# A change to a kernel

A Trainium2 kernel in raw Bass. Each change is traced through the code before it is run; then its result is given, and at the end why.

## The inputs

From the reference program:

~~~python
D_MODEL = 1024
BATCH = 1
SEQ = 1024
DEPTH = 2
DEC_BATCH = 8
DEC_SEQ = 1
PAST_LEN = 8192
PAGE_SIZE = 128
N_MIXERS = 2
N_S5_LAYERS = (DEPTH + 1) // 2
N_CONV_LAYERS = DEPTH // 2
S5_WIDTH = D_MODEL
S5_GROUP_CH = 16
S5_GROUPS = S5_WIDTH // S5_GROUP_CH
S5_STATE = 64
D_CONV = D_MODEL
CONV_W = 3
D_FF = 2816
ALPHA = (2.0 * DEPTH) ** 0.25
BETA = (8.0 * DEPTH) ** -0.25
LN_EPS = 1e-5
kernel_name = "hybrid_s5_shortconv_convffn_decode_step"
~~~

The reference program's inputs, by name, type and shape:

~~~text
x_prompt: float32 [1, 1024, 1024]
x_sample: float32 [8, 1, 1024]
c_prompt: float32 [1, 1024]
c_sample: float32 [8, 1024]
state_s5_re: float32 [1, 8, 64, 64]
state_s5_im: float32 [1, 8, 64, 64]
state_conv: float32 [1, 8, 2, 1024]
state_ffn: float32 [2, 8, 2, 5632]
w_ada: float32 [1024, 12288]
b_ada: float32 [12288]
s5_w_in: float32 [1, 1024, 1024]
s5_lam_re: float32 [1, 64, 64]
s5_lam_im: float32 [1, 64, 64]
s5_log_dt: float32 [1, 64]
s5_b_re: float32 [1, 64, 64, 16]
s5_b_im: float32 [1, 64, 64, 16]
s5_c_re: float32 [1, 64, 16, 64]
s5_c_im: float32 [1, 64, 16, 64]
s5_d: float32 [1, 1024]
s5_w_glu: float32 [1, 1024, 2048]
sc_w_in: float32 [1, 1024, 3072]
sc_conv_w: float32 [1, 3, 1024]
sc_w_out: float32 [1, 1024, 1024]
ffn_w_up: float32 [2, 1024, 5632]
ffn_conv_w: float32 [2, 3, 5632]
ffn_conv_b: float32 [2, 5632]
ffn_w_down: float32 [2, 2816, 1024]
ln_g: float32 [2, 2, 1024]
ln_b: float32 [2, 2, 1024]
~~~

## The kernel

This version passes the check below. Parts that the changes do not touch are left out, as marked.

~~~python
import math
from contextlib import ExitStack
import numpy as np
import concourse.bass as bass
from concourse import mybir
F32 = mybir.dt.float32
F32R = mybir.dt.float32r
I32 = mybir.dt.int32
ALU = mybir.AluOpType
ACT = mybir.ActivationFunctionType
D = 1024
KC = 8
SEQ = 1024
NS = 8
NT = SEQ + NS
TH = NT // 3
PT2 = SEQ - 2 * TH
# ... lines 18 to 29 left out
GC = 16
P = 64
NP_ = G // 2
L = 8
NCH = SEQ // L
ALPHA = 4.0 ** 0.25
EPS = 1e-5
ADA0 = 16
NG = (96 - ADA0) // 2
G_U = sum(P_STEP)
G_SCAN = (2, 2, 2, 2, 2, 1, 1)
U_S5, U_GLU, U_UP, U_SC = 8, 16, 4, 6
NUP = U_S5 + U_GLU + 4 * FC + 24
NU = U_S5 + U_GLU + 2 * (FC * 2 + FC) + 8 * 3 + 8
UP_GLU = U_S5
UP_F0 = UP_GLU + U_GLU
UP_SC = UP_F0 + 2 * FC
UP_F1 = UP_SC + 24
N_GLU = U_S5
N_F0 = N_GLU + U_GLU
N_SC = N_F0 + 3 * FC
N_F1 = N_SC + 32
# ... lines 52 to 59 stand in the diff
KPH = 9
def bc(ap, shape):
    return ap.to_broadcast(shape)
def trunk_kernel(nc, xT, cT, wada, bada, wstream, lam, bT, cS, dT, h0T, ident, stack, eye16, pmask, lnp,
                 cwf, cwc, stf, stc, yT, sfin, ssm, fb, fs1, cb, cs1):
    ctx = ExitStack()
    with ctx:
        def sem(name):
            return ctx.enter_context(nc.semaphore(name))
        def sb(name, shape, dt=F32, stack=ctx):
            return stack.enter_context(nc.sbuf_tensor(name, shape, dt))
        pack_dram = nc.dram_tensor("s5_pack", (KC, 128, PK), F32, kind="Internal").ap()
        k0_dram = nc.dram_tensor("s5_k0", (KC, 128, 128), F32, kind="Internal").ap()
        HH = sb("HH", [128, KC, NT], F32R)
        ex = ExitStack()
        XRAW = sb("XRAW", [128, KC, NT], F32, ex)
        ex.close()
        HL = sb("HL", [128, KC, NT], F32R)
        RAW = sb("RAW", [128, 2, 1024])
        ew = ExitStack()
        AW = sb("AW", [128, 8, 1024], F32, ew)
        ew.close()
        WH = sb("WH", [128, 4, 1024], F32R)
        WL = sb("WL", [128, 4, 1024], F32R)
        MOD = sb("MOD", [128, 96, 9])
# ... lines 85 to 89 left out
        LC = sb("LC", [128, 4, KC])
# ... lines 91 to 95 left out
        BADA = sb("BADA", [128, 96], F32, early)
# ... lines 97 to 101 left out
        UALL = sb("UALL", [128, KC, NT], F32, early)
# ... lines 103 to 124 left out
        XS = XRAW[:, :, SEQ:NT]
# ... lines 126 to 147 left out
        X = sb("X", [128, KC, NT])
        eh = ExitStack()
        LN0 = sb("LN0", [128, KC + 4, TH], F32, eh)
        GL0 = sb("GL0", [128, 4 * NT], F32, eh)
        ROWS2 = GL0[:, 2 * NT:4 * NT]
        eh.close()
        GH = sb("GH", [128, 4, NT], F32R)
        GL = sb("GL", [128, 4, NT], F32R)
        ROWS = sb("ROWS", [128, 4, NT + 2])
# ... lines 157 to 160 left out
        SMP = sb("SMP", [128, 2, KC, NS])
        PS = sb("PS", [128, 2, TH])
        U0, U1 = ROWS[:, 0, :], ROWS[:, 1, :]
        T0, T1 = ROWS[:, 2, 0:NT], ROWS[:, 3, 0:NT]
# ... lines 165 to 173 left out
        V0, V1 = ROWS[:, 0, 0:NT], ROWS[:, 1, 0:NT]
        second = LN0[:, :, :].rearrange("p k t -> p (k t)")
        CROWS = ((T0, U0, T1, U1), (second[:, 2 * NT:3 * NT], ROWS2[:, 0:2 + SEQ],
                                    second[:, 3 * NT:4 * NT], ROWS2[:, NT:NT + 2 + SEQ]))
        HF = XRAW
# ... lines 179 to 208 left out
        s_low = sem("first_low_half_ready")
        s_h = sem("h_ready")
# ... lines 211 to 243 left out
        s_yt = sem("y_gelu_taken")
        s_yb = sem("y_back_done")
        s_yf = sem("y_back_taken")
        s_hhy = sem("y_hi_written")
        s_ysd = sem("sample_y_summed")
        s_ysg = sem("sample_y_gelu")
        s_hl = sem("y_split")
        s_xl = sem("x_reloaded")
        s_late = sem("late_constants_loaded")
        s_row = sem("rows_used")
        s_conv = sem("gate_conv_ready")
        s_gelu = sem("gelu_ready")
        s_prod = sem("product_ready")
        s_ghi = sem("product_hi_written")
        s_g2 = sem("hidden_chunk_ready")
        s_xr = sem("residual_ready")
        s_part = sem("partial_sums_done")
        s_pev = sem("partial_sums_in_sbuf")
        s_mean = sem("mean_done")
        s_cent = sem("half_centered")
        s_sq = sem("half_squares_ready")
        s_var = sem("variance_done")
        s_sd = sem("inverse_deviation_ready")
# ... lines 267 to 272 stand in the diff
        s_y4 = sem("output_chunk_of_gpsimd_ready")
        s_st = sem("state_loaded")
        s_out = sem("outputs_stored")
        s_fout = sem("ffn_state_stored")
        N_CST, N_CST2 = 4, 9
        block = ctx.enter_context(nc.Block())
        @block.sync
        def _(sp):
            sp.dma_start(SC[:, :, :], cT).then_inc(s_c, 16)
            for dst, src in ((LAM[:, :, :], lam), (BADA[:, :], bada), (IDN[:, :], ident), (STK[:, :], stack)):
                sp.dma_start(dst, src).then_inc(s_cst, 16)
            for p in range(4):
                for f, u in ((2 * p, 2 * p), (2 * p + 1, 8 + 2 * p)):
                    sp.dma_start(FIRST[f], wada[u:u + 2, :, :].rearrange("a p n -> p a n")).then_inc(s_first[f], 16)
                for k in range(2 * p, 2 * p + 2):
                    sp.dma_start(XRAW[:, k, :], xT[:, k, :]).then_inc(s_xin[k], 16)
                if p == 2:
                    for i in range(2):
                        sp.dma_start(BR[:, i], bT[i]).then_inc(s_br, 16)
                if p < 2:
                    sp.dma_start(RAW[:, p, :], wstream[S_ORD[p], :, :]).then_inc(s_raw[p], 16)
            for dst, src in ((LNP[:, :, :, :], lnp),
                             (CR[:, 0], cS[0]), (CR[:, 1], cS[1]),
# ... lines 296 to 385 left out
            sp.dma_start(X[:, :, :], xT).then_inc(s_xl, 16)
# ... lines 387 to 399 left out
            for t, s in ((0, s_y2), (1, s_y4)):
                sp.wait_ge(s, KC)
                sp.dma_start(yT[:, :, TH * t:TH * (t + 1)], X[:, :, TH * t:TH * (t + 1)]).then_inc(s_out, 16)
            for k, waits in ((0, ((s_y2, KC + 2),)), (2, ((s_y2, KC + 3), (s_y4, KC + 1))),
# ... lines 404 to 406 left out
                sp.dma_start(yT[:, k:k + 2, 2 * TH:NT], X[:, k:k + 2, 2 * TH:NT]).then_inc(s_out, 16)
            sp.wait_ge(s_out, 16 * 12)
        @block.gpsimd
        def _(pool):
# ... lines 411 to 414 left out
            def split_unit(n, slot):
                pool.wait_ge(s_raw[slot % 2], 8 * (n - slot % 2) + 16)
                pool.tensor_tensor(WH[:, slot, :], RAW[:, slot % 2, :], bc(ZERO[:, :], [128, 1024]), ALU.add).then_inc(s_hi, 1)
                pool.wait_ge(s_hi, n + 1)
                pool.tensor_tensor(WL[:, slot, :], RAW[:, slot % 2, :], WH[:, slot, :].bitcast(F32), ALU.subtract)\
                    .then_inc(s_unit, 1)
            def low_unit(n, slot):
                pool.wait_ge(s_raw[slot % 2], 8 * (n - slot % 2) + 16)
                pool.wait_ge(s_hi, n + 1)
                pool.tensor_tensor(WL[:, slot, :], RAW[:, slot % 2, :], WH[:, slot, :].bitcast(F32), ALU.subtract)\
                    .then_inc(s_unit, 1)
            def samples(p):
                ks = slice(2 * p, 2 * p + 2)
                hs, xs = CB[:, ks, 0:NS], XRAW[:, ks, SEQ:NT]
# ... lines 429 to 431 left out
                pool.tensor_tensor(hs, xs, MOD[:, 8 + 2 * p:10 + 2 * p, 1:9], ALU.mult)
                pool.drain()
                pool.tensor_tensor(hs, hs, xs, ALU.add)
                pool.drain()
                pool.tensor_tensor(hs, hs, MOD[:, ks, 1:9], ALU.add)
                pool.drain()
                pool.tensor_tensor(HH[:, ks, SEQ:NT], hs, bc(ZERO[:, :].unsqueeze(2), [128, 2, NS]), ALU.add)
                pool.drain()
                pool.tensor_tensor(HL[:, ks, SEQ:NT], hs, HH[:, ks, SEQ:NT].bitcast(F32), ALU.subtract).then_inc(s_xsmp, 1)
            def product(out, a, b, v):
                pool.tensor_tensor(v[0], a[0], b[0], ALU.mult)
                pool.tensor_tensor(v[1], a[1], b[1], ALU.mult)
                pool.tensor_tensor(v[2], a[0], b[1], ALU.mult)
                pool.tensor_tensor(v[3], a[1], b[0], ALU.mult)
                pool.drain()
                pool.tensor_tensor(out[0], v[0], v[1], ALU.subtract)
                m = pool.tensor_tensor(out[1], v[2], v[3], ALU.add)
# ... lines 449 to 456 left out
            def factors(t, lv0, levels):
# ... lines 458 to 460 left out
                for lv in range(levels):
# ... lines 462 to 464 left out
                    last = product([t[:, pl, :, m:2 * m] for pl in range(2)], [t[:, pl, :, 0:m] for pl in range(2)], u, v)
                return last
# ... lines 467 to 505 left out
                    ups_(ups)
                    seq[0:4] = [(s_up, 3 * up + 9 + i) for i in range(4)]
                    for g in range(1, groups):
                        ups_(ups)
                        seq.extend([(s_down, dn + 24 * g + 8 * (g == groups - 1))] * 2)
                    seq.extend([(s_down, dn + 24 * groups)] * 2)
                    return seq
                out += phase(UP_F0, D_F0, FC // 2, 4)
                out += phase(UP_SC, D_SC, 4, 6)
                out += phase(UP_F1, D_F1, FC // 2, 4)
                return out
            used = users()
            assert len(used) == NU
            def straight(lo, hi):
                for n in range(lo, hi):
                    pool.wait_ge(*used[n - 4])
                    split_unit(n, n % 4)
            def looped(lo, count):
                with pool.Fori(0, count) as a:
                    for q in range(12):
                        s, v = used[lo + q - 4]
                        step = 24 if s is s_up else 48
                        assert used[lo + q - 4 + 12 * (count - 1)] == (s, v + step * (count - 1))
# ... lines 529 to 550 stand in the diff
            straight(N_F0 + 6, N_F0 + 12)
            looped(N_F0 + 12, 4)
            straight(N_F0 + 60, N_SC)
            layer_norm(1, N_SC)
            straight(N_SC + 6, N_F1)
            layer_norm(2, N_F1)
            straight(N_F1 + 6, N_F1 + 12)
            looped(N_F1 + 12, 4)
            straight(N_F1 + 60, NU)
            for t, lo, hi in ((1, 0, 4), (1, 4, KC), (2, 3, 4)):
                pool.wait_ge(s_xn, 18 + 2 * t + hi // KC + 1)
                for k in range(lo, hi):
                    xk = X[:, k, TH * t:TH * (t + 1)]
                    pool.tensor_scalar(xk, xk, LC[:, 2, k:k + 1], LC[:, 3, k:k + 1], ALU.mult, ALU.add).then_inc(s_y4, 1)
        @block.tensor
        def _(pe):
            def ada_partial(a, out):
                pe.wait_ge(s_adain[a % 2], 16 * (a // 2 + 1))
                for i in range(4):
                    for g in range(4):
                        k = 4 * (g % 2) + i
                        m = pe.matmul(out[32 * g:32 * (g + 1), :], SCP[:, k, :],
                                      ADA[:, a % 2, g // 2, 128 * k:128 * (k + 1)],
# ... lines 574 to 579 left out
            def up_half(slot, t, k0, k1=None):
                o = BK[3 * (slot % 2) + t][:, 0:TH]
                for k in range(k0, k1 or k0 + KC // 2):
                    wh = WH[:, slot, 128 * k:128 * (k + 1)]
                    wl = WL[:, slot, 128 * k:128 * (k + 1)]
                    hh, hl = HH[:, k, TH * t:TH * (t + 1)], HL[:, k, TH * t:TH * (t + 1)]
# ... lines 586 to 656 left out
            def to_tokens(j):
                us = UALL[:, S_ORD[j], 0:SEQ].rearrange("p (n s) -> p s n", s=L)
# ... lines 659 to 673 left out
            def first_glu(t, lo, hi):
# ... lines 675 to 677 left out
                for i in range(lo, hi):
                    k = S_ORD[i]
                    wh, wl = WH[:, 0, 128 * k:128 * (k + 1)], WL[:, 0, 128 * k:128 * (k + 1)]
                    hh, hl = HH[:, k, TH * t:TH * (t + 1)], HL[:, k, TH * t:TH * (t + 1)]
# ... lines 682 to 691 left out
            def third_of_u(m, k0, k1):
                n, t = 2 + m // 3, m % 3
                o = BK[U_BANK[m]][:, 0:TH]
                for k in range(k0, k1):
                    wh = WH[:, n % 2, 128 * k:128 * (k + 1)]
                    wl = WL[:, n % 2, 128 * k:128 * (k + 1)]
                    hh, hl = HH[:, k, TH * t:TH * (t + 1)], HL[:, k, TH * t:TH * (t + 1)]
                    pe.matmul(o, wh, hh, start=k == 0, stop=False)
                    pe.matmul(o, wh, hl, start=False, stop=False)
                    last = pe.matmul(o, wl, hh, start=False, stop=k == KC - 1)
                return last
# ... lines 703 to 769 left out
            def outputs(j):
# ... lines 771 to 779 left out
                for q in range(4):
                    for pl in range(2):
                        for g2 in range(2):
                            rows = slice(64 * g2, 64 * (g2 + 1))
# ... lines 784 to 787 left out
            def back(j):
# ... lines 789 to 793 left out
                for s in range(L):
                    for h in range(2):
                        rows = slice(64 * h, 64 * (h + 1))
# ... lines 797 to 846 left out
            def third(o, slot, t, between=None):
                for k in range(KC):
# ... lines 849 to 852 left out
                    hh, hl = HH[:, k, TH * t:TH * (t + 1)], HL[:, k, TH * t:TH * (t + 1)]
# ... lines 854 to 874 left out
            def mean_part(li, t):
                if li == 0:
                    pe.wait_ge(s_row, 8 + 2 * t)
                elif t < 2:
                    pe.wait_ge(s_dev, LD_[li] + (32 if t and li == 3 else 16 * t + 24) + 2)
                else:
                    pe.wait_ge(s_xr, li + 1)
                for k in (0, 2, 4, 6, 1, 3, 5, 7):
                    g = k // 2
                    m = pe.matmul(BK[VB[li][t]][32 * g:32 * (g + 1), 0:TH], ONES[:, 0:32], X[:, k, TH * t:TH * (t + 1)],
# ... lines 885 to 901 left out
            def last_glu(t, lo, hi, between=None):
                ev = 3 * (UP_GLU + 12)
                for i in range(lo, hi):
# ... lines 905 to 948 left out
            def tail(li, up_done, a, b):
                d = LD_[li]
                def items(pair, j, t, lo, hi):
# ... lines 952 to 954 left out
                    for o in range(lo, hi):
# ... lines 956 to 960 left out
                        else:
                            pe.wait_ge(s_dev, d + i - 1)
                        down_item(BK[TB[i % 4]][:, 0:TH], slot, g0, t, o)
                items(a, 0, 0, 0, 8)
                items(a, 8, 1, 0, 8)
                items(b, 16, 0, 0, 8)
                if li == 3:
                    last_items(a, b, items)
                    return
                items(a, 24, 2, 0, 2)
                pe.wait_ge(s_ev, 3 * up_done)
                mean_part(li, 0)
                items(a, 24, 2, 2, 4)
                mean_sum(li, 0)
                items(a, 24, 2, 4, 8)
                items(b, 32, 1, 0, 2)
                variance_part(li, 0)
                items(b, 32, 1, 2, 4)
                variance_sum(li, 0)
                items(b, 32, 1, 4, 8)
                items(b, 40, 2, 0, 4)
                mean_part(li, 1)
# ... lines 983 to 988 stand in the diff
                    wh = WH[:, slot, 128 * k:128 * (k + 1)]
                    wl = WL[:, slot, 128 * k:128 * (k + 1)]
                    return wh, wl, HH[:, k, TH * t:TH * (t + 1)], HL[:, k, TH * t:TH * (t + 1)]
                def high(q, t):
                    pe.wait_ge(s_unit, n0 + q + 1)
                    pe.wait_ge(s_xn, 2 * (3 * li + t) + 2)
                    for h in range(2):
                        pe.wait_ge(s_hhi, 2 * (3 * li + t) + h + 1)
                        for k in range(4 * h, 4 * h + 4):
                            wh, wl, hh, hl = chunk(q, t, k)
                            pe.matmul(BK[FB4[li][q][t]][:, 0:TH], wh, hh, start=k == 0, stop=False)
                            pe.matmul(BK[FB4[li][q][t]][:, 0:TH], wl, hh, start=False, stop=False)
                def lows(q, t):
                    for k in range(KC):
                        wh, wl, hh, hl = chunk(q, t, k)
                        m = pe.matmul(BK[FB4[li][q][t]][:, 0:TH], wh, hl, start=False, stop=k == KC - 1)
                    m.then_inc(s_up, 1)
                def unit(q, t, between=None):
                    pe.wait_ge(s_unit, n0 + q + 1)
                    third(BK[FB4[li][q][t]][:, 0:TH], (n0 + q) % 4, t, between).then_inc(s_up, 1)
                if li:
                    pe.wait_ge(s_dev, LD_[li] + 44 + 3)
# ... lines 1011 to 1017 stand in the diff
                pe.wait_ge(s_xr, li + 1)
                if li == 0:
                    pe.wait_ge(s_ev, 3 * UP_F0)
                mean_part(li, 2)
                unit(2, 0, {4: lambda: mean_sum(li, 2)})
                unit(3, 0)
                high(0, 1)
# ... lines 1025 to 1031 stand in the diff
                unit(2, 1)
                pe.wait_ge(s_xn, 2 * (3 * li + 2) + 2)
                unit(3, 1)
                pe.wait_ge(s_smp, li + 1)
# ... lines 1036 to 1042 stand in the diff
                    pe.wait_ge(s_ev, 3 * u0 + FREE4[q])
                    unit(q, 2)
            def hidden_phase(li, n0, u0, d0, c0, up_n, groups):
                first_four(li, n0, u0)
                for q in range(4, up_n):
                    if q == 5:
                        pe.wait_ge(s_ev, 3 * u0 + 12)
                    up_unit(n0 + q, (n0 + q) % 4, u0 + q)
                per = up_n + 2
                pairs = []
                for i in range(groups):
                    if i < groups - 1:
                        for q in range(up_n):
                            if up_n * (i + 1) + q == 5:
                                pe.wait_ge(s_ev, 3 * u0 + 12)
                            off = up_n + per * i + q
                            up_unit(n0 + off, (n0 + off) % 4, u0 + up_n * (i + 1) + q)
                    off = (2 * up_n + per * i) if i < groups - 1 else up_n + per * i
                    pair = (n0 + off, (n0 + off) % 4, c0 + 2 * i + 2, 2 * (i % 2))
                    if i < groups - 2:
                        n, slot, chunks_ready, g0 = pair
                        down_pair(n, slot, d0 + 24 * i, chunks_ready, g0)
# ... lines 1065 to 1072 left out
        def _(act):
# ... lines 1074 to 1083 left out
            for p in range(4):
# ... lines 1085 to 1088 left out
                for i in range(2):
                    k = 2 * p + i
                    m = act.activation(MOD[:, k, :], BK[6][:, 256 + 9 * i:256 + 9 * (i + 1)], ACT.Identity,
                                       bias=BADA[:, k:k + 1])
                m.then_inc(s_fmod, 1)
                act.wait_ge(s_ftr, 2 * p + 2)
                for i in range(2):
                    k = 2 * p + i
                    act.activation(LC[:, 0, k:k + 1], BK[7][:, 256 + 9 * i:257 + 9 * i], ACT.Identity, bias=LC[:, 1, k:k + 1])
                    m = act.activation(MOD[:, 8 + k, :], BK[7][:, 256 + 9 * i:256 + 9 * (i + 1)], ACT.Identity,
                                       bias=BADA[:, 8 + k:9 + k])
                m.then_inc(s_fmod, 1)
                act.drain()
                for k in range(2 * p, 2 * p + 2):
                    act.wait_ge(s_xin[k], 16)
                    xk = XRAW[:, k, 0:SEQ]
                    act.activation(HH[:, k, 0:SEQ], xk, ACT.Identity, bias=MOD[:, k, 0:1], scale=LC[:, 0, k:k + 1])
                    act.activation(xk, xk, ACT.Identity, bias=MOD[:, k, 0:1], scale=LC[:, 0, k:k + 1]).then_inc(s_hx, 1)
# ... lines 1107 to 1116 left out
            def take_mod(a, sums):
                act.wait_ge(s_asum, a + 1)
                for i in range(2):
                    u = ADA0 + 2 * a + i
                    m = act.activation(MOD[:, u, :], sums[:, 9 * i:9 * (i + 1)], ACT.Identity, bias=BADA[:, u:u + 1])
# ... lines 1122 to 1153 left out
            def b_diagonal(j):
# ... lines 1155 to 1158 left out
                for g2 in range(2):
                    rows = slice(64 * g2, 64 * (g2 + 1))
# ... lines 1161 to 1163 left out
            def sample_outputs(j):
# ... lines 1165 to 1169 left out
                for g2 in range(2):
                    rows = slice(64 * g2, 64 * (g2 + 1))
                    for pl in range(2):
                        m = act.activation(CD[rows, pl, :, g2, :], CR[rows, pl, 4 * j:4 * j + 4, :], ACT.Copy,
                                           scale=float(1 - 2 * pl))
# ... lines 1175 to 1221 left out
            def take_back(j):
                c = S_ORD[j]
                act.wait_ge(s_ysd, j + 1)
                act.activation(UALL[:, c, SEQ:NT], SQ_[:, 6, 0:8], ACT.Gelu_apprx_tanh)
# ... lines 1226 to 1230 left out
                act.activation(HH[:, c, :], UALL[:, c, :], ACT.Copy).then_inc(s_hhy, 1)
# ... lines 1232 to 1255 left out
            def glu_rows(n, first):
                for vg in range(2):
                    if vg == 0 and not first:
                        act.wait_ge(s_row, n)
                    for t in range(3):
                        act.wait_ge(s_up, 3 * UP_GLU + 6 * n + 3 * vg + t + 1)
                        act.activation((T0, T1)[vg][:, TH * t:TH * (t + 1)], BK[3 * vg + t][:, 0:TH],
                                       (ACT.Copy, ACT.Sigmoid)[vg]).then_inc(s_ev, 1)
            glu_rows(0, True)
            with act.Fori(1, KC - 2) as n:
                glu_rows(n, False)
            act.wait_ge(s_row, KC - 2)
            def last_glu_rows(t, lo, hi):
                for i in range(lo, hi):
                    act.wait_ge(s_up, 3 * (UP_GLU + 12) + 4 * t + i + 1)
                    act.activation((T0, T1, V0, V1)[i][:, TH * t:TH * (t + 1)], BK[(t, 3 + t, 6, 7)[i]][:, 0:TH],
                                   (ACT.Copy, ACT.Sigmoid)[i % 2]).then_inc(s_ev, 1)
            def layer_norm(li):
                last = li == 3
                cols = [slice(TH * t, TH * (t + 1)) for t in range(3)]
                def partial(t, var):
                    act.wait_ge(s_part, 2 * (3 * li + t) + var + 1)
                    b = BK[(VB, MB)[var][li][t]]
                    act.activation(PS[:, var, :], b[:, 0:TH], ACT.Copy, scale=float(D // 32)).then_inc(s_pev, 1)
                def squares(t):
                    for h in range(2):
                        k = slice(4 * h, 4 * h + 4)
# ... lines 1283 to 1290 stand in the diff
                    act.wait_ge(s_var, 3 * li + t + 1)
                    act.activation(LTS[li][:, t % 2, :], BK[VB[li][t]][:, 0:TH], ACT.Abs_reciprocal_sqrt, bias=EPST[:, :])\
                        .then_inc(s_sd, 1)
                def modulate(t, h):
                    act.wait_ge(s_xn, 2 * (3 * li + t) + h + 1)
                    w = TH if t < 2 else PT2
                    for k in range(4 * h, 4 * h + 4):
                        xk = X[:, k, cols[t]]
                        if last:
                            act.activation(xk, xk, ACT.Identity, bias=LC[:, 3, k:k + 1], scale=LC[:, 2, k:k + 1]).then_inc(s_y2, 1)
                        else:
# ... lines 1302 to 1312 stand in the diff
                    for k in range(lo, hi):
                        xk = X[:, k, cols[2]]
                        act.activation(xk, xk, ACT.Identity, bias=LC[:, 3, k:k + 1], scale=LC[:, 2, k:k + 1]).then_inc(s_y2, 1)
                if last:
                    partial(0, 0)
                    squares(0)
                    partial(0, 1)
                    deviation(0)
                    partial(1, 0)
                    modulate(0, 0)
                    modulate(0, 1)
                    squares(1)
                    partial(1, 1)
                    deviation(1)
                    partial(2, 0)
                    squares(2)
                    partial(2, 1)
                    deviation(2)
                    act.wait_ge(s_xn, 6 * li + 5)
                    affine(0, 3)
                    act.wait_ge(s_xn, 6 * li + 6)
                    affine(KC - 1, KC)
# ... lines 1335 to 1371 left out
            def ffn_row(c, vg, t, b, rows):
# ... lines 1373 to 1375 left out
                w = TH if t < 2 else PT2
# ... lines 1377 to 1379 left out
                act.activation(Tr[:, TH * t:TH * (t + 1)], b[:, 0:TH], ACT.Identity,
                               bias=cwr[:, bass.ds(row, 1), 3:4].rearrange("p a b -> p (a b)"),
                               scale=cwr[:, bass.ds(row, 1), 2:3].rearrange("p a b -> p (a b)")).then_inc(s_ev, 1)
# ... lines 1383 to 1418 left out
                        one((2 + h) % 4, 4 * a + 2 + h)
                for c in range(FC - 4, FC):
                    one(c % 4, c)
            def short_conv(u0, c0, after_first):
                for c in range(8):
                    if c == 1:
                        after_first()
                    for q in range(3):
                        u = u0 + 3 * c + q
                        if q == 0 and c == 0:
                            act.wait_ge(s_g2, c0)
                        for t in range(3):
                            i = u - u0
                            act.wait_ge(s_up, 3 * u0 + 4 * t + i + 1 if i < 4 else 3 * u + t + 1)
                            b = BK[FB4[1][i][t] if i < 4 else 3 * (u % 2) + t]
                            dst = (U0[:, 2 + TH * t:2 + TH * (t + 1)], U1[:, 2 + TH * t:2 + TH * (t + 1)],
                                   T1[:, TH * t:TH * (t + 1)])[q]
                            act.activation(dst, b[:, 0:TH], ACT.Copy).then_inc(s_ev, 1)
                    act.wait_ge(s_prod, c0 + c + 1)
                    act.activation(GH[:, c % 4, :], T0, ACT.Copy).then_inc(s_ghi, 1)
            layer_norm(0)
            act.wait_ge(s_late, 32)
# ... lines 1441 to 1447 stand in the diff
                act.wait_ge(s_fout, 32)
                act.dma_start(CWF[:, :, :, :], cwf[1]).then_inc(s_late, 16)
                act.dma_start(STF[:, :, :, :], stf[1]).then_inc(s_late, 16)
# ... lines 1451 to 1457 stand in the diff
        def _(dve):
            ts, tt, stt = dve.tensor_scalar, dve.tensor_tensor, dve.scalar_tensor_tensor
            fence = dve.drain
            M, A, S_ = ALU.mult, ALU.add, ALU.subtract
            def q(i):
                return Q[:, i, :]
            MAGIC = 12582912.0
            def rounded(out, x, scale, add=0.0):
                ts(out, x, scale, add, M, A)
                fence()
                ts(out, out, MAGIC, None, A)
                fence()
                ts(out, out, MAGIC, None, S_)
                fence()
            def exact_exp(out, x, n, r, p):
                rounded(n, x, 1.4426950408889634)
                ts(n, n, -126.0, 127.0, ALU.max, ALU.min)
                fence()
                stt(r, n, -0.693359375, x, M, A)
                fence()
                stt(r, n, 2.12194440e-4, r, M, A)
                fence()
                ts(p, r, 1.0 / 40320.0, None, M)
# ... lines 1481 to 1484 left out
                ts(p, p, 1.0, None, A)
                ts(n, n, 127.0, None, A)
# ... lines 1487 to 1489 left out
                ts(QI[:, :], QI[:, :], 23, None, ALU.logical_shift_left)
# ... lines 1491 to 1502 left out
            def chunks_low(p):
                for k in range(2 * p, 2 * p + 2):
                    dve.wait_ge(s_hx, k + 1)
                    tt(HL[:, k, 0:SEQ], XRAW[:, k, 0:SEQ], HH[:, k, 0:SEQ].bitcast(F32), S_).then_inc(s_xfree, 1)
# ... lines 1507 to 1513 left out
            ts(LC[:, 1, :], BADA[:, 8:16], 1.0, None, A).then_inc(s_b1, 1)
# ... lines 1515 to 1530 left out
            ts(q(11), q(9), 1.0 / 362880.0, None, M)
            ts(q(12), q(9), -1.0 / 3628800.0, None, M)
# ... lines 1533 to 1540 left out
            ts(q(12), q(12), 1.0, None, A)
            for i in range(4):
                ts(q(13 + i), q(7), float(i), None, ALU.is_equal)
# ... lines 1544 to 1569 left out
            ts(q(0), ap(0, 1), -1.0, None, A)
# ... lines 1571 to 1674 left out
            def masked_u(j):
# ... lines 1676 to 1678 left out
                tt(UM[:, :, :], PM[:, :, :], bc(UALL[:, c:c + 1, SEQ:NT], [128, 4, NS]), M).then_inc(s_um, 1)
# ... lines 1680 to 1712 left out
            def states_out(j):
                RC, RS = (ROT[j % 2][:, 512 * i:512 * (i + 1)].rearrange("p (a b) -> p a b", a=4) for i in range(2))
                v = [TQ[:, i] for i in range(4)]
                prs = slice(4 * S_ORD[j], 4 * S_ORD[j] + 4)
# ... lines 1717 to 1732 left out
            def sample_y(j):
# ... lines 1734 to 1737 left out
                dve.tensor_reduce(SQ_[:, 5, 0:8], w.rearrange("p a b -> p b a"), mybir.AxisListType.X, A)
# ... lines 1739 to 1742 left out
                stt(SQ_[:, 6, 0:8], UALL[:, c, SEQ:NT], DSK[:, c:c + 1], SQ_[:, 5, 0:8], M, A).then_inc(s_ysd, 1)
            def y_low(j):
                dve.wait_ge(s_hhy, j + 1)
                c = S_ORD[j]
                tt(HL[:, c, :], UALL[:, c, :], HH[:, c, :].bitcast(F32), S_).then_inc(s_hl, 1)
# ... lines 1748 to 1766 left out
            with dve.Fori(0, KC - 2) as n:
                xn = X[:, bass.ds(n, 1), :].rearrange("p a b -> p (a b)")
                gm = MOD[:, bass.ds(16 + n, 1), :].rearrange("p a b -> p (a b)")
                ts(xn, xn, ALPHA, None, M)
# ... lines 1771 to 1773 left out
                stt(xn[:, 0:SEQ], T0[:, 0:SEQ], gm[:, 0:1], xn[:, 0:SEQ], M, A)
                tt(T1[:, SEQ:NT], T0[:, SEQ:NT], gm[:, 1:9], M)
                fence()
                tt(xn[:, SEQ:NT], xn[:, SEQ:NT], T1[:, SEQ:NT], A).then_inc(s_row, 1)
            for n in range(KC - 2, KC):
                ts(X[:, n, :], X[:, n, :], ALPHA, None, M)
            dve.memset(FSA[:, 0:4, :], 0.0).then_inc(s_dev, 2)
            dve.memset(FSA[:, 4:8, :], 0.0).then_inc(s_xr, 1)
            def last_glu(t):
                p = slice(TH * t, min(TH * (t + 1), SEQ))
                c = slice(SEQ, NT)
                for i, n in enumerate(range(KC - 2, KC)):
                    a, b = ((T0, T1), (V0, V1))[i]
                    w = slice(TH * t, TH * (t + 1))
# ... lines 1788 to 1790 left out
                    m = stt(X[:, n, p], a[:, p], MOD[:, 16 + n, 0:1], X[:, n, p], M, A)
                    if t == 2:
                        tt(b[:, c], a[:, c], MOD[:, 16 + n, 1:9], M)
                        fence()
                        m = tt(X[:, n, c], X[:, n, c], b[:, c], A)
                    m.then_inc(s_row, 1)
            def ln_constants(li, last):
                g, b = LNP[:, li, 0, :], LNP[:, li, 1, :]
                al = 1.0 if last else ALPHA
                fence()
                ts(LC[:, 2, :], g, al, None, M)
                ts(LC[:, 3, :], b, al, None, M)
                if not last:
                    sh, sc = (MOD[:, 8 * (3 * li + 3) + 8 * i:8 * (3 * li + 3) + 8 * (i + 1), 0] for i in range(2))
                    stt(LC[:, 0, :], sc, 1.0, g, A, M)
                    stt(LC[:, 1, :], sc, 1.0, b, A, M)
                    fence()
                    tt(LC[:, 1, :], LC[:, 1, :], sh, A)
                fence()
            def take_third(d, gsec, t):
                w = TH if t < 2 else PT2
                for o in range(KC):
# ... lines 1813 to 1815 left out
                    if t == 2:
                        tt(FSA[:, o, :], FSA[:, o, :], b[:, PT2:TH], A)
                    xo = X[:, o, TH * t:TH * t + w]
                    stt(xo, b[:, 0:w], MOD[:, gsec + o, 0:1], xo, M, A).then_inc(s_dev, 1)
# ... lines 1820 to 1822 left out
            def end_down(gsec):
                fence()
                tt(FSA[:, :, :], FSA[:, :, :], MOD[:, gsec:gsec + 8, 1:9], M)
                fence()
                tt(X[:, :, SEQ:NT], X[:, :, SEQ:NT], FSA[:, :, :], A)
                fence()
                dve.memset(FSA[:, :, :], 0.0).then_inc(s_xr, 1)
            def tail_take(li, j, gsec, t, lo, hi):
                w = TH if t < 2 else PT2
                for o in range(lo, hi):
# ... lines 1833 to 1835 left out
                    if t == 2:
                        tt(FSA[:, o, :], FSA[:, o, :], b[:, PT2:TH], A)
                    xo = X[:, o, TH * t:TH * t + w]
                    stt(xo, b[:, 0:w], MOD[:, gsec + o, 0:1], xo, M, A).then_inc(s_dev, 1)
            def layer_norm(li, gsec=None):
                last = li == 3
                cols = [slice(TH * t, TH * (t + 1)) for t in range(3)]
                LT = LTS[li]
                def center(t, halves=(0, 1)):
                    dve.wait_ge(s_mean, 3 * li + t + 1)
                    for h in halves:
                        x = X[:, 4 * h:4 * h + 4, cols[t]]
                        tt(x, x, bc(BK[MB[li][t]][:, 0:TH].unsqueeze(1), [128, 4, TH]), S_).then_inc(s_cent, 1)
                def newton(t):
                    r, y = LT[:, t % 2, :], BK[MB[li][t]][:, 0:TH]
                    dve.wait_ge(s_sd, 3 * li + t + 1)
                    stt(y, BK[VB[li][t]][:, 0:TH], EPS, r, A, M)
                    fence()
                    stt(y, y, -0.5, r, M, M)
                    fence()
                    stt(y, y, 1.5, r, A, M)
                    fence()
                def scale(t, h):
                    x = X[:, 4 * h:4 * h + 4, cols[t]]
                    m = tt(x, x, bc(BK[MB[li][t]][:, 0:TH].unsqueeze(1), [128, 4, TH]), M)
                    m.then_inc(s_xn, 1)
                def sample_h():
                    xs = X[:, :, SEQ:NT]
                    gb = [bc(LNP[:, li, i, :].unsqueeze(2), [128, KC, NS]) for i in range(2)]
                    o = 8 * (3 * li + 3)
                    fence()
                    tt(SMP[:, 0], xs, gb[0], M)
                    fence()
                    tt(SMP[:, 0], SMP[:, 0], gb[1], A)
# ... lines 1870 to 1881 stand in the diff
                take = lambda j, t, lo, hi: tail_take(li, j, gsec, t, lo, hi)
                if last:
                    take(16, 0, 0, 8)
                    take(24, 1, 0, 4)
                    center(0, (0,))
                    take(24, 1, 4, 5)
                    center(0, (1,))
                    take(24, 1, 5, 8)
                    take(32, 2, 0, 3)
                    newton(0)
                    take(32, 2, 3, 4)
                    scale(0, 0)
                    take(32, 2, 4, 5)
                    scale(0, 1)
                    take(32, 2, 5, 7)
                    center(1, (0,))
                    take(32, 2, 7, 8)
                    take(40, 2, 0, 1)
                    center(1, (1,))
                    take(40, 2, 1, 8)
                    end_down(gsec)
                    newton(1)
                    center(2)
                    scale(1, 0)
                    scale(1, 1)
                    newton(2)
                    scale(2, 0)
                    scale(2, 1)
                    fence()
                    for k in range(4, KC - 1):
                        xk = X[:, k, cols[2]]
                        ts(xk, xk, LC[:, 2, k:k + 1], LC[:, 3, k:k + 1], M, A).then_inc(s_y3, 1)
                    return
                if li:
                    take(16, 0, 0, 8)
                    take(24, 2, 0, 4)
                    center(0, (0,))
                    take(24, 2, 4, 5)
                    center(0, (1,))
                    take(24, 2, 5, 8)
                    take(32, 1, 0, 4)
                    newton(0)
                    take(32, 1, 4, 5)
                    scale(0, 0)
                    take(32, 1, 5, 6)
                    scale(0, 1)
                    take(32, 1, 6, 8)
# ... lines 1929 to 1936 stand in the diff
                else:
                    last_glu(0)
                    ln_constants(0, False)
                    center(0)
                    last_glu(1)
                    newton(0)
                    scale(0, 0)
                    scale(0, 1)
                    center(1)
                    low(0, 0)
                    low(0, 1)
                    last_glu(2)
                newton(1)
# ... lines 1950 to 1955 stand in the diff
                scale(2, 0)
                scale(2, 1)
                sample_h()
                low(2, 0)
                low(2, 1)
                dve.memset(U0[:, 0:2], 0.0)
                dve.memset(U1[:, 0:2], 0.0)
                fence()
            def hidden_split(c_all, slot, rows=CROWS[0]):
                dve.wait_ge(s_ghi, c_all)
                tt(GL[:, slot, :], rows[0], GH[:, slot, :].bitcast(F32), S_).then_inc(s_g2, 1)
            def ffn_conv(cc, u0, between=None, rows=CROWS[0], taken=(3, 6)):
                cwr = CWF[:, :, :, :].rearrange("p a b c -> p (a b) c")
                for i, vg in enumerate((1, 0)):
                    Tr, Ur = rows[2 * vg:2 * vg + 2]
                    row = 2 * cc + vg
                    cw = [cwr[:, bass.ds(row, 1), i:i + 1].rearrange("p a b -> p (a b)") for i in range(2)]
                    st = [STF[:, bass.ds(row, 1), i, :].rearrange("p a b -> p (a b)") for i in range(2)]
                    dve.wait_ge(s_ev, 3 * u0 + taken[i] + 6 * cc)
                    stt(Tr[:, 0:SEQ], Ur[:, 1:1 + SEQ], cw[1], Tr[:, 0:SEQ], M, A)
                    stt(Tr[:, SEQ:NT], st[1], cw[1], Tr[:, SEQ:NT], M, A)
                    fence()
                    if vg == 0 and between:
                        between()
                    stt(Tr[:, SEQ:NT], st[0], cw[0], Tr[:, SEQ:NT], M, A)
                    last = stt(Tr[:, 0:SEQ], Ur[:, 0:SEQ], cw[0], Tr[:, 0:SEQ], M, A)
                    if vg == 1:
                        last.then_inc(s_conv, 1)
# ... lines 1984 to 2018 left out
            def short_conv(u0, c0, d0, gsec):
                def product(c):
                    dve.wait_ge(s_ev, 3 * (u0 + 3 * c + 2))
                    tt(U0[:, 2:2 + NT], U0[:, 2:2 + NT], U1[:, 2:2 + NT], M)
                    fence()
                    w0, w1, w2 = (CWC[:, c, i:i + 1] for i in range(3))
                    dve.tensor_copy(CB[:, c, :], U0[:, NT + 2 - 10:NT + 2])
                    ts(T0, U0[:, 2:2 + NT], w2, None, M)
                    fence()
                    stt(T0[:, 0:SEQ], U0[:, 1:1 + SEQ], w1, T0[:, 0:SEQ], M, A)
                    stt(T0[:, SEQ:NT], STC[:, c, 1, :], w1, T0[:, SEQ:NT], M, A)
                    fence()
                    stt(T0[:, SEQ:NT], STC[:, c, 0, :], w0, T0[:, SEQ:NT], M, A)
                    stt(T0[:, 0:SEQ], U0[:, 0:SEQ], w0, T0[:, 0:SEQ], M, A)
# ... lines 2033 to 2079 left out
def kernel(**inputs):
# ... lines 2081 to 2116 left out
    outs = {"yT": (128, KC, NT), "sfin": (128, 2, NP_), "ssm": (128, 2, NP_, NS), "fb": (2, 128, 2 * FC, 10),
# ... lines 2118 to 2141 left out
    got = (
        y[None, :SEQ], y[SEQ:, None],
# ... lines 2144 to 2150 left out
~~~

## The check

Each version is built for the chip and then run in the instruction-level simulator with its race detector on. The run must end, and the outputs must be finite and agree with the reference within bounds. A version can fail by a data race, a semaphore race, a deadlock, NaN or inf, wrong values, a read of memory that it has not written, or a refusal by the build. The simulator fills memory that was never written with NaN and refuses most reads of bytes that still belong to an earlier tile.

## Change 1, to the kernel above

~~~diff
--- before.py
+++ after.py
@@ -52,8 +52,8 @@
 D_F0, D_SC = 0, 24 * (FC // 2)
 D_F1 = D_SC + 24 * 4
 C_F0, C_SC, C_F1 = 0, FC, FC + 8
-def h_low(li, t):
-    return 3 * li + t + 1
+H_DVE = (0, 3, 5)
+HF_POOL = ((None, None, 0), (2, 4, 6), (8, 10, 12))
 LD_ = (None, D_F0 + 24 * (FC // 2 - 2), D_SC + 48, D_F1 + 24 * (FC // 2 - 2))
 PK_WT, PK_CA, PK_BD, PK_CD, PK_ROT = 0, 1024, 2176, 2432, 2688
 PK = PK_ROT + 1024
@@ -267,6 +267,7 @@
         s_xn = sem("half_normalized")
         s_smp = sem("sample_h_ready")
         s_hhi = sem("half_h_hi_ready")
+        s_hf = sem("half_h_ready_of_gpsimd")
         s_xup = sem("alpha_x_ready")
         s_y2 = sem("output_chunk_ready")
         s_y3 = sem("last_output_chunk_ready")
@@ -529,22 +530,44 @@
                         pool.wait_ge(s, v + step * a)
                         split_unit(lo + q + 12 * a, (lo + q) % 4)
             def residual(li, t):
-                pool.wait_ge(s_h, 3 * li + max(t, 1) + 1)
+                pool.wait_ge(s_hhi, 2 * (3 * li + t) + 2)
+                if li == 0 and t < 2:
+                    pool.wait_ge(s_h, t + 1)
+                if t == 2:
+                    pool.wait_ge(s_smp, li + 1)
                 for k in range(KC):
                     xk = X[:, k, TH * t:TH * (t + 1)]
                     m = pool.tensor_scalar(xk, xk, LC[:, 2, k:k + 1], LC[:, 3, k:k + 1], ALU.mult, ALU.add)
                 if t == 2:
                     m.then_inc(s_xup, 1)
+            def h_full(li, t):
+                w = TH if t < 2 else PT2
+                for h in range(2):
+                    pool.wait_ge(s_xn, 2 * (3 * li + t) + h + 1)
+                    for k in range(4 * h, 4 * h + 4):
+                        m = pool.tensor_scalar(HF[:, k, TH * t:TH * t + w], X[:, k, TH * t:TH * t + w],
+                                               LC[:, 0, k:k + 1], LC[:, 1, k:k + 1], ALU.mult, ALU.add)
+                    m.then_inc(s_hf, 1)
+            def first_low(li):
+                for h in range(2):
+                    ks = slice(4 * h, 4 * h + 4)
+                    pool.wait_ge(s_hhi, 6 * li + h + 1)
+                    pool.wait_ge(s_hf, HF_POOL[li][0] + h + 1)
+                    m = pool.tensor_tensor(HL[:, ks, 0:TH], HF[:, ks, 0:TH], HH[:, ks, 0:TH].bitcast(F32), ALU.subtract)
+                m.then_inc(s_low, 1)
             def layer_norm(li, n):
                 straight(n, n + 2)
                 if li:
-                    pool.wait_ge(s_hhi, 6 * li + 1)
-                    pool.tensor_tensor(HL[:, 0:4, 0:TH], HF[:, 0:4, 0:TH], HH[:, 0:4, 0:TH].bitcast(F32), ALU.subtract)\
-                        .then_inc(s_low, 1)
-                    pool.wait_ge(s_xr, li + 1)
+                    h_full(li, 0)
+                    first_low(li)
+                else:
+                    pool.wait_ge(s_row, KC + 4)
                 straight(n + 2, n + 4)
+                if li:
+                    h_full(li, 1)
                 residual(li, 0)
                 residual(li, 1)
+                h_full(li, 2)
                 straight(n + 4, n + 6)
                 residual(li, 2)
             layer_norm(0, N_F0)
@@ -983,6 +1006,8 @@
                 items(b, 40, 2, 4, 6)
                 mean_sum(li, 1)
                 items(b, 40, 2, 6, 8)
+            def h_ready(li, t):
+                return (s_low, li) if li and t == 0 else (s_h, H_DVE[li] + t + (li == 0))
             def first_four(li, n0, u0):
                 def chunk(q, t, k):
                     slot = (n0 + q) % 4
@@ -1011,7 +1036,7 @@
                 high(0, 0)
                 high(1, 0)
                 variance_part(li, 1)
-                pe.wait_ge(s_h, h_low(li, 0))
+                pe.wait_ge(*h_ready(li, 0))
                 lows(0, 0)
                 lows(1, 0)
                 variance_sum(li, 1)
@@ -1025,7 +1050,7 @@
                 variance_part(li, 2)
                 high(1, 1)
                 variance_sum(li, 2)
-                pe.wait_ge(s_h, h_low(li, 1))
+                pe.wait_ge(*h_ready(li, 1))
                 lows(0, 1)
                 lows(1, 1)
                 pe.wait_ge(s_xn, 2 * (3 * li + 2) + 1)
@@ -1036,7 +1061,7 @@
                 for q in range(2):
                     pe.wait_ge(s_ev, 3 * u0 + FREE4[q])
                     high(q, 2)
-                pe.wait_ge(s_h, h_low(li, 2))
+                pe.wait_ge(*h_ready(li, 2))
                 for q in range(2):
                     lows(q, 2)
                 for q in range(2, 4):
@@ -1283,8 +1308,16 @@
                         act.wait_ge(s_cent, 2 * (3 * li + t) + h + 1)
                         act.activation(SQS[li][:, k], X[:, k, cols[t]], ACT.Square).then_inc(s_sq, 1)
                 def h_half(t, h):
-                    modulate(t, h)
-                    hi(t, h)
+                    if li == 0 and t == 0:
+                        modulate(t, h)
+                        hi(t, h)
+                        return
+                    act.wait_ge(s_xn, 2 * (3 * li + t) + h + 1)
+                    w = TH if t < 2 else PT2
+                    for k in range(4 * h, 4 * h + 4):
+                        m = act.activation(HH[:, k, TH * t:TH * t + w], X[:, k, TH * t:TH * t + w], ACT.Identity,
+                                           bias=LC[:, 1, k:k + 1], scale=LC[:, 0, k:k + 1])
+                    m.then_inc(s_hhi, 1)
                 def deviation(t):
                     if t == 2:
                         act.wait_ge(s_xn, 6 * li + 2)
@@ -1302,11 +1335,7 @@
                             act.activation(HF[:, k, TH * t:TH * t + w], X[:, k, TH * t:TH * t + w], ACT.Identity,
                                            bias=LC[:, 1, k:k + 1], scale=LC[:, 0, k:k + 1])
                 def hi(t, h):
-                    if last:
-                        return
                     act.drain()
-                    if t == 2 and h == 0:
-                        act.wait_ge(s_smp, li + 1)
                     k = slice(4 * h, 4 * h + 4)
                     act.activation(HH[:, k, cols[t]], HF[:, k, cols[t]], ACT.Copy).then_inc(s_hhi, 1)
                 def affine(lo, hi):
@@ -1441,7 +1470,7 @@
             act.wait_ge(s_h, 3)
             ffn(0, UP_F0, C_F0, 0)
             layer_norm(1)
-            act.wait_ge(s_h, 6)
+            act.wait_ge(s_h, H_DVE[1] + 2)
             act.dma_start(fb[0], FB[:, :, :]).then_inc(s_fout, 16)
             act.dma_start(fs1[0], STF[:, :, 1, :]).then_inc(s_fout, 16)
             def next_constants():
@@ -1451,7 +1480,7 @@
             short_conv(UP_SC, C_SC, next_constants)
             layer_norm(2)
             act.wait_ge(s_late, 64)
-            act.wait_ge(s_h, 9)
+            act.wait_ge(s_h, H_DVE[2] + 2)
             ffn(2, UP_F1, C_F1, FC)
             layer_norm(3)
         @block.vector
@@ -1870,12 +1899,20 @@
                     fence()
                     stt(SMP[:, 1], MOD[:, o + 8:o + 16, 1:9], 1.0, SMP[:, 0], A, M)
                     fence()
-                    tt(HF[:, :, SEQ:NT], SMP[:, 1], MOD[:, o:o + 8, 1:9], A).then_inc(s_smp, 1)
+                    tt(HF[:, :, SEQ:NT], SMP[:, 1], MOD[:, o:o + 8, 1:9], A)
+                    fence()
+                    dve.tensor_copy(HH[:, :, SEQ:NT], HF[:, :, SEQ:NT]).then_inc(s_smp, 1)
+                    fence()
+                def h_full(t):
+                    fence()
+                    for k in range(KC):
+                        ts(HF[:, k, cols[t]], X[:, k, cols[t]], LC[:, 0, k:k + 1], LC[:, 1, k:k + 1], M, A)
+                    fence()
                 def low(t, h):
                     k = slice(4 * h, 4 * h + 4)
                     dve.wait_ge(s_hhi, 2 * (3 * li + t) + h + 1)
-                    if li and t == 0:
-                        dve.wait_ge(s_low, li)
+                    if li or t == 2:
+                        dve.wait_ge(s_hf, HF_POOL[li][t] + h + 1)
                     m = tt(HL[:, k, cols[t]], HF[:, k, cols[t]], HH[:, k, cols[t]].bitcast(F32), S_)
                     if h == 1:
                         m.then_inc(s_h, 1)
@@ -1929,8 +1966,6 @@
                     take(40, 2, 0, 6)
                     center(1, (0,))
                     take(40, 2, 6, 7)
-                    if not last:
-                        low(0, 1)
                     center(1, (1,))
                     take(40, 2, 7, 8)
                     end_down(gsec)
@@ -1950,6 +1985,8 @@
                 scale(1, 0)
                 scale(1, 1)
                 center(2)
+                if li == 0:
+                    h_full(1)
                 low(1, 0)
                 low(1, 1)
                 newton(2)
~~~

### Trace

1. Hunks in order.
- `h_low` is replaced by `H_DVE` and `HF_POOL`.
- A new semaphore `s_hf` appears.
- Pool `residual` gets new waits (`s_hhi`, `s_h`, `s_smp`). Pool `h_full` writes `HF`, `first_low` writes both halves of `HL` third 0, and `layer_norm` is reordered, with a wait on `s_row` for li 0 and the `s_xr` wait gone.
- PE waits go through `h_ready`.
- ACT `h_half` writes `HH` straight from `X` except at li 0, t 0. `hi` loses its `last` return and its `s_smp` wait.
- ACT `s_h` values become 3, 5, 7.
- DVE `sample_h` also writes `HH[:, :, SEQ:NT]`. DVE gains `h_full(1)` for li 0, `low` waits `s_hf`, and `low(0, 1)` leaves the li>0 branch.

2. Memory and widths. `XRAW` is allocated and closed just before `HL` of the same shape, and `HF = XRAW`, so `HF` and `HL` are the same bytes. `low` is in place. NT=1032, TH=344, PT2=1024-688=336. Third 2 is columns 688 to 1031; Pool writes 688 to 1023 and DVE writes 1024 to 1031. They are disjoint and together cover the third.

3. Does `s_h` still count right? DVE increments at `h == 1` only. For li 0, t=0,1,2 gives 1,2,3, and `h_ready` gives 0+t+1. For li 1 only t=1,2 run `low`, giving 4,5, and `H_DVE[1] + t` is 4,5. For li 2 they give 6,7, against 5+1 and 5+2. The ACT waits 3, 5, 7 match the final `low` of each layer.

4. Does `s_hf` count right? Li 0 runs only `h_full(0, 2)`, giving 1,2, and `low(2,h)` waits 0+h+1. Li 1: t=0 gives 3,4; t=1 gives 5,6; t=2 gives 7,8; bases 2,4,6. Li 2: 9 to 14; bases 8,10,12. Each increment sits on the last of four instructions. Each Pool core takes instructions in order and completion needs all eight, so it covers the earlier three. At li 0, t 0 and t 1 skip the wait: `if li or t == 2`.

5. Pool reads what Pool just wrote in `first_low`. No drain stands there, but `pool.wait_ge(s_hf, HF_POOL[li][0] + h + 1)` is a completion wait. `HH` is guarded by `s_hhi >= 6*li + h + 1`. `s_low` reaches li, and the PE waits exactly `(s_low, li)` before `lows(0, 0)`. DVE no longer touches third 0 for li>0, so dropping its `s_low` wait leaves nothing open.

6. Can `residual` overwrite `X` too early? Its readers are:
- ACT `h_half`, finished at `s_hhi >= 2*(3*li+t)+2`.
- DVE `h_full(1)` at li 0, before `low(1,1)`, covered by `s_h >= 2`.
- Pool `h_full`, covered at t=0 by Pool's own `s_hf` waits in `first_low` and at t=2 by its `s_hi` waits in `straight(n + 4, n + 6)`; at t=1 it is only earlier on the same queue, with no completion wait between.
- DVE `sample_h`, covered by `s_smp >= li+1` for t=2.

At li 0, t 0, ACT `modulate` precedes the `hi` that counts `s_hhi`. `end_down` writes only sample columns, and t=2 waits for `s_smp`, issued after it. The removed `s_xr` wait therefore protects nothing in thirds 0 and 1.

7. Can the new `HF` writes destroy `HL` bytes that the PE still reads? Pool waits `s_xn` for the same third. DVE sets it after `newton`, which needs `s_sd`, hence `s_var`, hence PE work issued after the previous phase's up matmuls. MATMULs complete in program order. At li 0, `last_glu` has consumed those matmuls through `s_row` before the mean of that third. The direct `HH` writes by ACT have the same protection.

8. Sample columns. `tt(HF[:, :, SEQ:NT], ...)`, `fence()`, `tensor_copy(HH[:, :, SEQ:NT], ...)` with `s_smp`, then `fence()`. The PE has `pe.wait_ge(s_smp, li + 1)` before `high(q, 2)`. ACT writes only w=336 columns at t=2, so no write overlaps. `low(2, h)` reads Pool's part after `s_hf` and its own after the fence. The output is F32R and the input F32 in SBUF, a cast on VectorE; DVE already writes F32R in `tt(HL, ...)`. The Trainium skill does not say how a float32r cast rounds there, but HL is HF minus HH, so the pair still represents HF if the cast rounds.

9. Values. ACT computes `HH` from scale times x plus bias; Pool or DVE computes `HF` as mult then add. The last bit may differ, but HL = HF - HH absorbs it. For li 0, t 0, `hi` still drains before copying `HF`, and `low` waits `s_hhi` for the same half before overwriting it. DVE `h_full(1)` has fences on both sides.

10. Deadlock at li 0. Pool waits `s_row` at KC+4=12: six from the Fori and two from each of three `last_glu` calls, so 12. DVE reaches `last_glu(2)` after `low(0, 1)`, which needs ACT `s_hhi` 2 and no Pool unit beyond those already split. The PE needs units n+2 and n+3 first in `unit(2,0)` and `unit(3,0)`, after `mean_part(0, 2)`, which itself waits 8+4=12. Pool splits them before blocking in `residual(0, 0)`.

11. Deadlock at li 1 and 2.
- Pool `straight(n, n+2)` needs `s_down` at 24*(groups-1)+8, reached once `a` has 24 items and `b` its first 8.
- `h_full(li,0)` needs `scale(0,*)`, done inside the tail.
- The PE blocks on `s_low` after `high(1, 0)` and `variance_part(1)`, with both units already available.
- Pool then splits n+2 and n+3 (all tail downs issued) before waiting for `scale(1,*)`, which depends on `variance_sum(1)` past the `s_low` wait.
- DVE `low(1, 0)` waits for Pool `h_full(li, 1)`, which needs only `scale(1,*)`. `center(2)` before it needs `mean_sum(2)` in `unit(2, 0)`, whose slot is ready.
- `h_full(li,2)` precedes `straight(n+4, n+6)`, whose `s_up` needs `lows(q, 2)`, so no cycle closes.

12. `hi` without its `last` return: the li 3 branch printed calls only `partial`, `squares`, `deviation`, `modulate` and `affine`. The non-last ACT order and the location of `SQS` and `LTS` are left out. `LC` rewrites come after DVE has waited `s_hf` for the last Pool read of LC rows 0 and 1; the waits on `s_xup` are left out and unchanged. Pool's two `[P, 1]` scalars are both F32, the form `residual` already uses.

13. Weighing: no fault follows from the printed lines. The riskiest new access is Pool writing `HF` over `HL` bytes while DVE later subtracts in place; `dve.wait_ge(s_hf, HF_POOL[li][t] + h + 1)` closes it, and the `s_xn` wait closes the earlier PE reads. What remains is the F32R `tensor_copy` and the unseen scratch placement. The forecast is a pass.

Verdict before the run: it passes the check (chance of passing: 82 in 100).

### Result

The version passed the check. It also gave the right result on a Trainium2 chip.

## Why change 1 passed

A near version failed with a data race:

~~~text
RaceCondition: Single-core race (core 0)
READ(X) without proper synchronization with prior op WRITE(X) which is DVE instruction #602, but this READ is only synchronized with DVE instructions through #601.
Prior Instruction I-22096 : DVE TensorTensor out=[dt.float32@X_set+344:[[8256, 128], [1032, 4], [1, 344]]] in=[dt.float32@X_set+344:[[8256, 128], [1032, 4], [1, 344]], dt.float32@bank1_set:[[512, 128], [0, 4], [1, 344]]] op=AluOpType.mult  update:S[half_normalized]++1
[cut]
~~~

From that version to this one:

~~~diff
--- before.py
+++ after.py
@@ -1905,4 +1905,5 @@
                     fence()
                 def h_full(t):
+                    fence()
                     for k in range(KC):
                         ts(HF[:, k, cols[t]], X[:, k, cols[t]], LC[:, 0, k:k + 1], LC[:, 1, k:k + 1], M, A)
~~~

The place that could most easily break is the read of `X` that moved from ACT to DVE. At li 0, third 1, ACT used to build `HF` after waiting on `s_xn`. Now DVE runs `scale(1, 0)`, `scale(1, 1)`, `center(2)`, then `h_full(1)`, whose `ts` reads the very columns that `scale` wrote. `newton(1)` ends in a fence, but before the `scale` calls. `center(2)` waits only on `s_mean` and touches third 2. The sole line that orders the read behind the write is the opening `fence()` of `h_full`.

The near version lacks exactly that line. Its message names a DVE multiply into `X_set+344`, four chunks by 344 columns, with `bank1_set` as second input and an update of `half_normalized`: the form of `scale(1, 0)`. The reader was synchronized only through #601, the writer being #602. The message does not print the reader; it is likely the first `ts` of `h_full(1)`. The deciding rule is on the Trainium skill's Vector engine page: the pipeline DRAIN after each DVE op does not make a same-engine read-after-write safe. That page adds that one intervening DVE op removed the fault measured on the chip, and here `scale(1, 1)` and `center(2)` stand between; the message shows that the checker asks for the fence all the same.

The Pool versions of `h_full` are ordered by `s_xn`. `low` is ordered behind Pool's writes by `s_hf`, behind DVE's `h_full(1)` by its closing fence, and at li 0, third 0 behind ACT by `s_hhi`. The version passed the simulator and, in a separate run, gave the right result on the chip.

The trace in hindsight. The forecast was right. Step 9 holds the deciding fact, "`h_full(1)` has fences on both sides", but gives it no argument: it never names `scale(1, 0)` as the writer of the bytes read, and step 13 ranks the Pool write to `HF` as riskiest instead. The counts agree with the code: `s_h` at 3, 5, 7; `s_hf` bases 0, 2, 4, 6, 8, 10, 12; `s_row` at 12; the tail's 24 and 8 items. Step 12 rested partly on the left-out ACT order and the places of `SQS` and `LTS`. The pass settles those doubts and the F32R copy of step 8 for the simulator, and the chip run gives a right result with them.

To carry over. When a computation moves to the engine that produced its input, the old cross-engine wait disappears: check for a fence or completion wait between that engine's last write of those bytes and the moved read, and do not count a fence placed before the write, or a wait on another engine's semaphore unless that engine had itself waited for the write before it signalled.
